# Transformer layer: windowed attention with pooling mixer, then routed mixture of experts

A Trainium2 kernel in raw Bass, and a series of changes to it. Each change is traced through the code, then its result is given.

The kernel normalises 512 tokens and 16 meta rows, transposes them on the tensor engine, projects them, and runs block attention with sinks over four passes of 128 queries beside a pooling mixer. It then adds the residual, picks the top 4 of 32 experts per token, and loops over rounds and experts, gathering up to `CAP` rows, running gate, up and down matmuls, and scatter-adding the results into `sums`. Each engine has its own program. Counting semaphores order them: an instruction raises one with `then_inc`, and a reader waits for a running total with `wait_ge`. On the vector engine the helper `then` also waits for the instruction just issued; the eight PSUM banks are shared by all phases.

## The inputs

The reference program's inputs, by name, type and shape:

~~~text
x: float32 [1, 512, 1024]
meta_tokens: float32 [16, 1024]
norm_mix_g: float32 [1, 1024]
w_in: float32 [1, 1024, 1280]
b_in: float32 [1, 1280]
attn_sinks: float32 [1, 8]
w_pool: float32 [1, 4, 128, 128]
pool_scale: float32 [1, 512]
w_out: float32 [1, 1024, 1024]
norm_ffn_g: float32 [1, 1024]
w_router: float32 [1, 1024, 32]
b_router: float32 [1, 32]
w_gate: float32 [1, 32, 1024, 1024]
b_gate: float32 [1, 32, 1024]
w_up: float32 [1, 32, 1024, 1024]
b_up: float32 [1, 32, 1024]
w_down: float32 [1, 32, 1024, 1024]
b_down: float32 [1, 32, 1024]
norm_final_g: float32 [1024]
~~~

## The kernel

This version passes the check below. Parts that the changes do not touch are left out, as marked.

~~~python
from contextlib import ExitStack
import concourse.bass as bass
from concourse import mybir
F32 = mybir.dt.float32
BF16 = mybir.dt.bfloat16
F32R = mybir.dt.float32r
U32 = mybir.dt.uint32
I32 = mybir.dt.int32
ALU = mybir.AluOpType
ACT = mybir.ActivationFunctionType
AX = mybir.AxisListType
P = 128
D = 1024
KC = D // P
SEQ = 512
NT = SEQ // P
META = 16
HD = 64
SCALE = HD ** -0.5
HEADS = 8
HALF = HEADS // 2
PREV = 64 + META
KEYS = PREV + P
NG = 4
POOL_WINDOWS = (2, 4, 8, 16)
NE = 32
TOPK = 4
CAP = 96
ROUNDS = -(-SEQ // CAP)
LIMIT, ALPHA = 7.0, 1.702
EPS = 1e-5
NEG = -1e30
FAR = 1.0e6
UNROLL = 4
BODIES = NE // UNROLL
SPLIT = 5
UNITS = 6
COLS = 512
AHEAD = 2
NEP = NE + AHEAD
FIRST_SUMS = 32
def build(nc, a, out):
    ctx = ExitStack()
    with ctx:
        def sb(name, shape, dt=F32):
            return ctx.enter_context(nc.sbuf_tensor(name, shape, dt))
        def lent(name, shape, dt=F32):
            with nc.sbuf_tensor(name, shape, dt) as t:
                return t
        def sem(name):
            return ctx.enter_context(nc.semaphore(name))
        normed_rows = nc.dram_tensor("normed_rows", (SEQ, D), F32).ap()
        sums = nc.dram_tensor("sums", (SEQ + CAP, D), F32).ap()
# ... lines 54 to 68 left out
        diffT = ring[1][:, 4 * SEQ:8 * SEQ].rearrange("p (c n) -> p c n", c=4)
        probs = ring[2][:, 0:HEADS * KEYS].rearrange("p (h k) -> p h k", h=HEADS)
        o = HEADS * KEYS
        probsT_rows = [ring[2][:, o:o + 1024]]
        o += 1024
        L = META + SEQ
# ... lines 75 to 145 left out
        VG_MIX, VG_FFN, VB_Q, VB_K, VB_P, V_SCALE = 0, 8, 16, 20, 21, 25
# ... lines 147 to 186 left out
        bank = [ctx.enter_context(nc.psum_tensor(f"bank{i}", [P, 512], F32)) for i in range(8)]
# ... lines 188 to 225 left out
        def col(v, n):
            return vec[:, v:v + n]
        def spread(ap, n):
            return ap.unsqueeze(2).to_broadcast([ap.shape[0], ap.shape[1], n])
        weight = [a["w_gate"], a["w_up"], a["w_gate"], a["w_up"], a["w_down"], a["w_down"]]
        which_half = [0, 0, 1, 1, 0, 1]
        def unit_src(at, u):
            c = which_half[u] * COLS
            whole = weight[u][0].rearrange("e d n -> (e d n)")
            return whole[bass.ds(at, D * D)].rearrange("(k p n) -> p k n", p=P, n=D)[:, :, c:c + COLS]
        def half_unit(ap, p):
            return ap[:, p * (KC // 2) * COLS:(p + 1) * (KC // 2) * COLS]
        block = ctx.enter_context(nc.Block())
        @block.sync
        def _(sp):
# ... lines 241 to 258 left out
            start = sp.alloc_register("unit_start")
            def load(e, u, wait=None):
                if wait is not None:
                    sp.reg_mul(start, e, D * D)
                    sp.reg_sub(start, start, COLS)
                    at = sp.snap(start, min_val=D * D - COLS, max_val=(NE - 1) * D * D - COLS) + COLS
                    freed(u, wait)
                else:
                    at = e * D * D
                sp.dma_start(slot[u], unit_src(at, u)).then_inc(weights_in[u], 16)
            def freed(u, A):
                if u >= 4:
                    sp.wait_ge(down_ready, A * 2 + (6 - u))
                else:
                    sp.wait_ge(gate_ready if u % 2 == 0 else up_ready, A * 2 + (1 + u // 2))
# ... lines 274 to 308 left out
        def _(pool):
# ... lines 310 to 336 left out
            for c in range(2):
                pool.dma_start(sums[SEQ:SEQ + CAP, c * (D // 2):(c + 1) * (D // 2)].rearrange("p (c n) -> p c n", c=2),
                               zeros[:].unsqueeze(1).to_broadcast([CAP, 2, D // 4])).then_inc(sums_landed, 16)
            g.tensor_scalar(minus_from[:], minus_from[:], 0.0, -1.0, ALU.is_ge, ALU.mult).then_inc(bias_step, 1)
            for i in range(3):
                g.affine_select(out=part_of[:], in_=part_of[:], compare_op=ALU.not_equal, fill=1.0, base=-i * NE,
                                pattern=[[-1, NE + 1]], channel_multiplier=1).then_inc(bias_step, 1)
                pool.wait_ge(bias_step, 2 + i)
            pool.wait_ge(bias_in, 16 * 9)
            g.tensor_scalar(bias_raw[:, D:2 * D], bias_raw[:, D:2 * D], 1.0, None, ALU.add).then_inc(bias_step, 1)
            pool.wait_ge(bias_step, 5)
            for i in range(2):
# ... lines 349 to 352 left out
                pool.wait_ge(bias_step, 7 + 3 * i)
                g.tensor_tensor(bias_raw, bias_raw, bias_parts[:], ALU.add).then_inc(bias_step, 1)
                pool.wait_ge(bias_step, 8 + 3 * i)
            g.tensor_copy(bias_parts[:], bias_raw).then_inc(parts_set, 1)
# ... lines 357 to 365 left out
            def pace_step(i):
                g.tensor_tensor(pace[0:1, i:i + 1], steps[0:1, 0:1], steps[0:1, 0:1], ALU.add)
            def gather(j, I):
                pool.wait_ge(place_set, I + 1)
                pace_step(j % UNROLL)
                g.indirect_dma_start(out=x_rows[j % 2], out_offset=None, in_=normed_rows,
                                     in_offset=bass.IndirectOffsetOnAxis(ap=from_row[0:CAP, j % UNROLL:j % UNROLL + 1],
                                                                         axis=0)
                                     ).then_inc(gathered[j % 2], 16)
            def stage_bias(e, j):
                g.tensor_copy(bias_row[:, j % 2, :], part_of[:, bass.ds(e, 1)].to_broadcast([3 * NE, CAP])
                              ).then_inc(bias_set, 1)
            with pool.Fori(0, rounds) as r:
# ... lines 379 to 381 left out
                with pool.Fori(0, BODIES) as b:
                    for j in range(UNROLL):
                        gather(j + AHEAD, r * NEP + b * UNROLL + (j + AHEAD))
                        stage_bias(b * UNROLL + (j + 1), j + 1)
                        A = r * NE + b * UNROLL + j
# ... lines 387 to 389 left out
                        g.indirect_dma_start(out=sums, out_offset=bass.IndirectOffsetOnAxis(
                                                 ap=to_row[0:CAP, j:j + 1], axis=0),
                                             in_=y_rows[j % 2], in_offset=None,
                                             compute_op=ALU.add).then_inc(sums_landed, 16)
                pool.wait_ge(bias_set, (r + 1) * (NE + 1))
                pace_step(2 * UNROLL)
        @block.scalar
        def _(act):
            s = nc.scalar
            for t in range(NT + 1):
                n = P if t < NT else META
                if t < NT:
                    act.wait_ge(x_in[t], 16)
                    s.activation(xn[:, t, :], hx[:, t, :], ACT.Square, accum_out=sq[:, t:t + 1]).then_inc(squared, 1)
                else:
                    act.wait_ge(meta_in, 16)
                    s.activation(meta_n, meta_x, ACT.Square, accum_out=sq[0:META, t:t + 1]).then_inc(squared, 1)
                act.wait_ge(var_set, t + 1)
                s.activation(rstd[0:n, t:t + 1], rstd[0:n, t:t + 1], ACT.Sqrt).then_inc(rooted, 1)
            b_in = a["b_in"][0]
            act.dma_start(bv, b_in[640:768].partition_broadcast(P)).then_inc(consts_in, 16)
            act.dma_start(sinks[:], a["attn_sinks"][0].partition_broadcast(P)).then_inc(consts_in, 16)
            act.dma_start(b_router[:], a["b_router"][0].partition_broadcast(P)).then_inc(consts_in, 16)
            act.dma_start(w_router[:], a["w_router"][0].rearrange("(k p) n -> p k n", p=P)).then_inc(consts_in, 16)
# ... lines 414 to 417 left out
            def split_high_part(i):
                high, whole, _ = parts_of[i]
                for p in range(2):
                    s.activation(half_unit(high, p), half_unit(whole, p), ACT.Copy).then_inc(split_high, 1)
            act.wait_ge(u_set, 2 * NT)
            split_high_part(0)
            act.wait_ge(wq_in, 16)
            split_high_part(1)
            act.wait_ge(vecs_set, 1)
            act.wait_ge(proj, 1)
            s.activation(kT, bank[0][:, 0:SEQ], ACT.Identity, bias=col(VB_K, 1)).then_inc(proj_set, 1)
            act.wait_ge(proj, 2)
            s.activation(k_prev[:, 0, 64:PREV], bank[5][:, 0:META], ACT.Identity, bias=col(VB_K, 1))
            for c in range(NG):
                i = s.activation(pT[:, c, 0:META], bank[5][:, META * (1 + c):META * (2 + c)], ACT.Identity,
                                 bias=col(VB_P + c, 1))
            i.then_inc(proj_set, 1)
            split_high_part(2)
            for c in range(4):
                act.wait_ge(proj, 4 + c)
                s.activation(qT[:, c, :], bank[1 + c][:], ACT.Identity, bias=col(VB_Q + c, 1)).then_inc(proj_set, 1)
            for m in range(NT):
                act.wait_ge(max_set, m + 1)
                for h in range(HEADS):
                    s.activation(probs[:, h, :], bank[h // 2][:, (h % 2) * KEYS:(h % 2 + 1) * KEYS], ACT.Exp,
                                 bias=negm[:, h:h + 1], scale=SCALE, accum_out=den[:, h:h + 1])
                s.activation(sink_e[:], sink_e[:], ACT.Exp).then_inc(exp_set, 1)
                act.wait_ge(proj, 8 + m)
                s.activation(pT[:, m, META:], bank[4][:], ACT.Identity, bias=col(VB_P + m, 1)).then_inc(p_set, 1)
                for g in range(2):
                    act.wait_ge(probs_T, 2 * m + g + 1)
                    s.activation(probsT_own[g], bank[6 if g == 0 else 1][:].rearrange("p (h q) -> p h q", h=4),
                                 ACT.Copy).then_inc(probsT_set[g], 1)
            for g in range(NG):
                act.wait_ge(pooled, g + 1)
                s.activation(mixT[:, 4 + g, :], bank[2 + g][:], ACT.Copy, scale=col(V_SCALE + g, 1)).then_inc(pooled_set, 1)
            def high_part(u, A, buffer, first=False):
                for p in range(2):
                    if p == 0:
                        act.wait_ge(weights_in[u], A * 16 + 16)
                        act.wait_ge(high_used, A * SPLIT + (u + 1))
                        if not first:
                            act.wait_ge(low_set, A * (2 * SPLIT) + (2 * u - 2))
                    s.activation(half_unit(high_of[buffer], p), half_unit(ring[u], p), ACT.Copy
                                 ).then_inc(high_set, 1)
            for t in range(NT):
                if t == NT - 1:
                    act.wait_ge(mixed, NT)
                    s.activation(den[:], den[:], ACT.Copy).then_inc(high_used, 2)
                    high_part(0, 0, 0, True)
                act.wait_ge(h_set, t + 1)
                s.activation(normed[:, t, :], hx[:, t, :], ACT.Square, accum_out=sq[:, t:t + 1]).then_inc(squared, 1)
                act.wait_ge(var_set, 6 + t)
                s.activation(rstd[:, t:t + 1], rstd[:, t:t + 1], ACT.Sqrt).then_inc(rooted, 1)
            act.dma_start(sums[0:SEQ, :].rearrange("(t p) d -> p t d", p=P), hx[:]).then_inc(sums_set, 16)
            act.wait_ge(xn_set, 9)
            act.dma_start(normed_rows.rearrange("(t p) d -> p t d", p=P), normed[:, :, :]).then_inc(normed_stored, 16)
            high_part(1, 0, 1, True)
            act.wait_ge(top_set, 1)
            s.activation(top_e[:], top_e[:], ACT.Exp).then_inc(top_exp, 1)
            s.activation(sink_e[:], sink_e[:], ACT.Copy).then_inc(y_scaled, 1)
            act.wait_ge(rounds_set, 1)
            rounds = act.value_load(rounds_i[0:1, 0:1], min_val=1, max_val=ROUNDS)
            with act.Fori(0, rounds) as r:
                with act.Fori(0, BODIES) as b:
                    for j in range(UNROLL):
                        A = r * NE + b * UNROLL + j
                        def sigmoid(h):
                            act.wait_ge(gate_capped, A * 2 + (h + 1))
                            s.activation(glu_t[:, h * COLS:(h + 1) * COLS], gate_t[:, h * COLS:(h + 1) * COLS],
                                         ACT.Sigmoid, scale=ALPHA).then_inc(sigmoids, 1)
                        def actT_out(h):
                            act.wait_ge(act_T, A * 2 + (h + 1))
                            for dst in (actT, act_high):
                                i = s.activation(dst[:, 4 * h:4 * h + 4, :],
                                                 bank[6 + h][:, 0:4 * CAP].rearrange("p (k n) -> p k n", k=4), ACT.Copy)
                            i.then_inc(actT_set, 1)
# ... lines 495 to 502 left out
                        for i, h in enumerate((1, 0)):
# ... lines 504 to 506 left out
                            s.activation(y_rows[j % 2][:, h * COLS:(h + 1) * COLS], bank[4 + h][0:CAP, :], ACT.Copy,
                                         scale=gate_c[0:CAP, j:j + 1]).then_inc(y_scaled, 1)
                        high_part(1, A + 1, j % 2)
            for t in range(NT):
                act.wait_ge(final_in[t], 16)
                s.activation(normed[:, t, :], hx[:, t, :], ACT.Square, accum_out=sq[:, t:t + 1]).then_inc(squared, 1)
                act.wait_ge(var_set, 10 + t)
                s.activation(rstd[:, t:t + 1], rstd[:, t:t + 1], ACT.Sqrt).then_inc(rooted, 1)
        @block.vector
        def _(dve):
            v = nc.vector
            seq = [0]
            def then(ins):
                seq[0] += 1
                ins.then_inc(dve_seq, 1)
                dve.wait_ge(dve_seq, seq[0])
            def norm(t, done, src, dst, n=P, weight=None):
                dve.wait_ge(squared, done + 1)
                v.tensor_scalar(rstd[0:n, t:t + 1], sq[0:n, t:t + 1], 1.0 / D, EPS, ALU.mult, ALU.add).then_inc(var_set, 1)
                dve.wait_ge(rooted, done + 1)
                then(v.reciprocal(rstd[0:n, t:t + 1], rstd[0:n, t:t + 1]))
                if weight is not None:
                    v.scalar_tensor_tensor(out=dst, in0=src, scalar=rstd[0:n, t:t + 1], in1=weight, op0=ALU.mult,
                                           op1=ALU.mult).then_inc(out_set, 1)
                else:
                    v.tensor_scalar(dst, src, rstd[0:n, t:t + 1], None, ALU.mult).then_inc(xn_set, 1)
            v.memset(block_of[:], 0.0)
            then(v.memset(unseen[:], 0.0))
            for q in (0, 64):
                v.memset(block_of[q:q + 1, 0:64], 1.0)
                v.memset(block_of[q + 32:q + 33, 64:128], 1.0)
                v.memset(unseen[q:q + 1, :, PREV + 64:KEYS], NEG)
                v.memset(unseen[q + 32:q + 33, :, 0:64], NEG)
                v.memset(unseen[q:q + 1, 0, 0:64], NEG)
            dve.wait_ge(vecs_T, 1)
            v.tensor_copy(vec[:, 0:29], bank[7][:, 0:29]).then_inc(vecs_set, 1)
            dve.wait_ge(vecs_set, 1)
            def u_out(t):
                for h in range(2):
                    dve.wait_ge(u_T, 2 * t + h + 1)
                    v.tensor_tensor(uT[:, 4 * h:4 * h + 4, t * P:(t + 1) * P],
                                    bank[(2 * t + h) % 4][:].rearrange("p (k n) -> p k n", k=4),
                                    spread(col(VG_MIX + 4 * h, 4), P), ALU.mult).then_inc(u_set, 1)
            for t in range(NT):
                norm(t, t, hx[:, t, :], xn[:, t, :])
                if t:
                    u_out(t - 1)
            norm(NT, NT, meta_x, meta_n, META)
            u_out(NT - 1)
            dve.wait_ge(u_T, 2 * NT + 1)
            v.tensor_tensor(uT_meta, bank[4][:, 0:KC * META].rearrange("p (k n) -> p k n", k=KC),
                            spread(col(VG_MIX, KC), META), ALU.mult).then_inc(u_set, 1)
            def split_low_part(i):
                high, whole, low = parts_of[i]
                for p in range(2):
                    dve.wait_ge(split_high, 2 * i + p + 1)
                    v.tensor_tensor(half_unit(low, p), half_unit(whole, p), half_unit(high, p), ALU.subtract
                                    ).then_inc(split_low, 1)
            split_low_part(0)
            split_low_part(1)
            v.memset(k_prev[:, 0, 0:64], 0.0)
            v.memset(v_prev[0:64, 0, :], 0.0)
            dve.wait_ge(proj_set, 2)
            for m in range(1, NT):
                v.tensor_copy(k_prev[:, m, 0:64], kT[:, m * P - 64:m * P])
                v.tensor_copy(k_prev[:, m, 64:PREV], k_prev[:, 0, 64:PREV])
            dve.wait_ge(proj, 3)
            dve.wait_ge(consts_in, 16 * 5)
            then(v.tensor_tensor(v_own, bank[6][:].rearrange("p (m n) -> p m n", m=NT),
                                 bv.unsqueeze(1).to_broadcast([P, NT, P]), ALU.add))
            for m in range(NT):
                v.tensor_tensor(v_prev[64:PREV, m, :], bank[5][0:META, 128:256], bv[0:META, :], ALU.add)
                if m:
                    i = v.tensor_copy(v_prev[0:64, m, :], v_own[64:128, m - 1, :])
            i.then_inc(v_set, 1)
            split_low_part(2)
            def pool_windows(g):
                dve.wait_ge(p_set, g + 1)
                src, w, lo = pT[:, g, :], 1, 0
                for i in range(g + 1):
                    dst = wsum[i % 2]
                    then(v.tensor_tensor(dst[:, lo + w:L], src[:, lo + w:L], src[:, lo:L - w], ALU.add))
                    src, lo, w = dst, lo + w, 2 * w
                v.scalar_tensor_tensor(out=diffT[:, g, :], in0=src[:, META:L], scalar=1.0 / POOL_WINDOWS[g],
                                       in1=pT[:, g, META:L], op0=ALU.mult, op1=ALU.subtract).then_inc(diff_set, 1)
            def mix_out_of(m):
                dve.wait_ge(attended, m + 1)
                v.tensor_copy(mixT[:, 0:4, m * P:(m + 1) * P], bank[7][:].rearrange("p (c q) -> p c q", c=4)
                              ).then_inc(mix_set, 1)
            for m in range(NT):
                dve.wait_ge(scored, m + 1)
                for i in range(4):
                    ins = v.tensor_reduce(mx[:, 2 * i:2 * i + 2],
                                          bank[i][:, 0:2 * KEYS].rearrange("p (h k) -> p h k", h=2), AX.X, ALU.max)
                then(ins)
                then(v.scalar_tensor_tensor(out=mx[:], in0=mx[:], scalar=SCALE, in1=sinks[:], op0=ALU.mult, op1=ALU.max))
                if m:
                    dve.wait_ge(exp_set, m)
                v.tensor_tensor(sink_e[:], sinks[:], mx[:], ALU.subtract)
                v.tensor_scalar(negm[:], mx[:], -1.0, None, ALU.mult).then_inc(max_set, 1)
                if m:
                    mix_out_of(m - 1)
                    pool_windows(m - 1)
                dve.wait_ge(exp_set, m + 1)
                then(v.tensor_tensor(den[:], den[:], sink_e[:], ALU.add))
                then(v.reciprocal(den[:], den[:]))
                v.tensor_tensor(probs[:], probs[:], spread(den[:], KEYS), ALU.mult).then_inc(probs_set, 1)
                for g in range(2):
                    dve.wait_ge(probs_T, 2 * m + g + 1)
                    v.tensor_copy(probsT_prev[g], bank[5 if g == 0 else 0][0:PREV, :].rearrange("p (h q) -> p h q", h=4)
                                  ).then_inc(probsT_set[g], 1)
            mix_out_of(NT - 1)
            pool_windows(NG - 1)
            def low_part(u, A, buffer, pieces=(0, 1)):
                for p in pieces:
                    dve.wait_ge(high_set, A * (2 * SPLIT) + (2 * u + p + 1))
                    v.tensor_tensor(half_unit(ring_low[u], p), half_unit(ring[u], p), half_unit(high_of[buffer], p),
                                    ALU.subtract).then_inc(low_set, 1)
            def residual(t):
                dve.wait_ge(mixed, t + 1)
                for h in range(2):
                    i = v.tensor_tensor(hx[:, t, h * 512:(h + 1) * 512], bank[2 * t + h][:],
                                        hx[:, t, h * 512:(h + 1) * 512], ALU.add)
                i.then_inc(h_set, 1)
            def f_out(t):
                for h in range(2):
                    dve.wait_ge(f_T, 2 * t + h + 1)
                    v.tensor_tensor(fT[:, 4 * h:4 * h + 4, t * P:(t + 1) * P],
                                    bank[2 * t + h][:].rearrange("p (k n) -> p k n", k=4),
                                    spread(col(VG_FFN + 4 * h, 4), P), ALU.mult).then_inc(f_set, 1)
            def top4(t):
                dve.wait_ge(routed, t + 1)
                then(v.scalar_tensor_tensor(out=logits[:, t, :], in0=bank[2 * t][:, 0:NE], scalar=rstd[:, t:t + 1],
                                            in1=b_router[:], op0=ALU.mult, op1=ALU.add))
                then(v.max(top[:, t, :], logits[:, t, :]))
                then(v.max_index(top_at[:, t, :], top[:, t, :], logits[:, t, :]))
            for t in range(NT):
                residual(t)
# ... lines 645 to 658 left out
            v.tensor_tensor(top_e[:], top[:, :, 0:TOPK], top[:, :, 0:1].to_broadcast([P, NT, TOPK]),
                            ALU.subtract).then_inc(top_set, 1)
            then(v.tensor_copy(top_f[:], top_at[:]))
            def over_experts(ap):
                return ap.unsqueeze(3).to_broadcast([P, NT, TOPK, NE])
            then(v.tensor_tensor(chosen, iota_exp[:].unsqueeze(1).unsqueeze(1).to_broadcast([P, NT, TOPK, NE]),
                                 over_experts(top_f[:, :, 0:TOPK]), ALU.is_equal))
            then(v.tensor_reduce(mask[:], chosen.rearrange("p t k e -> p t e k"), AX.X, ALU.add))
            v.tensor_copy(mask_b[:], mask[:]).then_inc(mask_set, 1)
            dve.wait_ge(mask_set, 1)
# ... lines 669 to 690 left out
            def mark(e):
                v.tensor_tensor(hot[:], iota_cap[:].unsqueeze(1).to_broadcast([P, NT, CAP]),
                                ranks[:, :, bass.ds(e, 1)].to_broadcast([P, NT, CAP]), ALU.is_equal)
                v.tensor_copy(place_in[:, :, 2:5], gate_parts[:, :, bass.ds(e * 3, 3)]).then_inc(hot_set, 1)
            def places(j, I):
                dve.wait_ge(place_ready, I + 1)
                j = j % UNROLL
                src = bank[7][0:CAP, 4 * CAP:4 * CAP + 6]
                v.tensor_reduce(token_f[0:CAP], src[:, 0:2], AX.X, ALU.add)
                v.tensor_reduce(gate_c[0:CAP, j:j + 1], src[:, 2:5], AX.X, ALU.add)
                v.tensor_scalar(to_f[0:CAP], src[:, 5:6], spare[0:CAP, 1:2], spare[0:CAP, 0:1],
                                ALU.mult, ALU.add).then_inc(ranks_moved, 1)
            def places_end(j, n):
                dve.wait_ge(ranks_moved, n)
                j = j % UNROLL
                v.tensor_copy(from_row[0:CAP, j:j + 1], token_f[0:CAP])
                v.tensor_tensor(to_row[0:CAP, j:j + 1], to_f[0:CAP], token_f[0:CAP], ALU.add).then_inc(place_set, 1)
            def x_out(n):
                for h in range(2):
                    k = slice(4 * h, 4 * h + 4)
                    dve.wait_ge(x_T, n + h + 1)
                    v.tensor_tensor(x_f[:, k, :], bank[7 - h][:, 0:4 * CAP].rearrange("p (k n) -> p k n", k=4),
                                    spread(col(VG_FFN + 4 * h, 4), CAP), ALU.mult).then_inc(xf_set, 1)
                for h in range(2):
                    k = slice(4 * h, 4 * h + 4)
# ... lines 716 to 723 left out
            with dve.Fori(0, rounds) as r:
                v.tensor_scalar(ranks[:], ranks[:], -float(CAP), None, ALU.add).then_inc(ranks_moved, 1)
                dve.wait_ge(ranks_moved, r * (NEP + 1) + 1)
                dve.wait_ge(sums_landed, r * (16 * NE) + FIRST_SUMS)
# ... lines 728 to 732 left out
                with dve.Fori(0, BODIES) as b:
                    for j in range(UNROLL):
                        A = r * NE + b * UNROLL + j
                        def cap_gate(h):
                            dve.wait_ge(gate_ready, A * 2 + (h + 1))
                            v.tensor_scalar(gate_t[:, h * COLS:(h + 1) * COLS], bank[2 * h][0:CAP, :], LIMIT, None,
                                            ALU.min).then_inc(gate_capped, 1)
                        def activate(h):
                            c = slice(h * COLS, (h + 1) * COLS)
                            dve.wait_ge(sigmoids, A * 2 + (h + 1))
                            v.tensor_tensor(glu_t[:, c], gate_t[:, c], glu_t[:, c], ALU.mult).then_inc(glu_set, 1)
                            dve.wait_ge(up_ready, A * 2 + (h + 1))
                            v.tensor_scalar(up_t[:, c], bank[2 * h + 1][0:CAP, :], LIMIT + 1.0, None, ALU.min
                                            ).then_inc(up_capped, 1)
                            dve.wait_ge(up_capped, A * 2 + (h + 1))
                            v.scalar_tensor_tensor(out=act_t[:, c], in0=up_t[:, c], scalar=1.0 - LIMIT,
                                                   in1=glu_t[:, c], op0=ALU.max, op1=ALU.mult).then_inc(act_set, 1)
                        def act_rest(h):
                            dve.wait_ge(actT_set, A * 2 + (h + 1))
                            k = slice(4 * h, 4 * h + 4)
                            v.tensor_tensor(act_low[:, k, :], actT[:, k, :], act_high[:, k, :], ALU.subtract
                                            ).then_inc(act_low_set, 1)
                        mark(b * UNROLL + (j + AHEAD))
# ... lines 756 to 774 left out
                    dve.wait_ge(g_final_in, 16)
                norm(t, 2 * NT + 1 + t, hx[:, t, :], normed[:, t, :], weight=g_final)
        @block.tensor
        def _(pe):
            mm = nc.tensor.matmul
            def tr(dst, src):
                return mm(dst, src, ident[0:src.shape[0], 0:src.shape[0]], start=True, stop=True, is_transpose=True)
            pe.wait_ge(consts_set, 2)
            pe.wait_ge(vec_in, 16 * 5)
            tr(bank[7][:, 0:29], vec_rows[0:29, :]).then_inc(vecs_T, 1)
            for t in range(NT):
                pe.wait_ge(xn_set, t + 1)
                if t >= 2:
                    pe.wait_ge(u_set, 2 * (t - 1))
                for h in range(2):
                    for k in range(4):
                        i = tr(bank[(2 * t + h) % 4][:, k * P:(k + 1) * P], xn[:, t, (4 * h + k) * P:(4 * h + k + 1) * P])
                    i.then_inc(u_T, 1)
            pe.wait_ge(xn_set, NT + 1)
            for k in range(KC):
                i = tr(bank[4][:, k * META:(k + 1) * META], meta_n[:, k * P:(k + 1) * P])
            i.then_inc(u_T, 1)
            pe.wait_ge(u_set, 2 * NT + 1)
            pe.wait_ge(vecs_set, 1)
            def project(dst, lhs, rhs):
                for k in range(KC):
                    i = mm(dst, lhs(k), rhs(k), start=k == 0, stop=k == KC - 1)
                return i
            def project_split(dst, w, c):
                for k in range(KC):
                    for of_w, of_u in ((0, 0), (1, 0), (0, 1)):
                        i = mm(dst, w[of_w][:, k, c * P:(c + 1) * P], u_parts[of_u][:, k, :],
                               start=k == 0 and of_w + of_u == 0, stop=k == KC - 1 and of_u == 1)
                return i
            pe.wait_ge(wkv_in, 16)
            project(bank[0][:, 0:SEQ], lambda k: wkv[:, k, 0:128], lambda k: uT[:, k, :]).then_inc(proj, 1)
            pe.wait_ge(wp_in, 16)
            project(bank[5][:, 0:META], lambda k: wkv[:, k, 0:128], lambda k: uT_meta[:, k, :])
            for c in range(NG):
                project(bank[5][:, META * (1 + c):META * (2 + c)], lambda k: wp[:, k, c * P:(c + 1) * P],
                        lambda k: uT_meta[:, k, :])
            project(bank[5][0:META, 128:256], lambda k: uT_meta[:, k, :], lambda k: wkv[:, k, 128:256]).then_inc(proj, 1)
            for m in range(NT):
                i = project(bank[6][:, m * P:(m + 1) * P], lambda k: uT[:, k, m * P:(m + 1) * P],
                            lambda k: wkv[:, k, 128:256])
            i.then_inc(proj, 1)
            pe.wait_ge(split_low, 4)
            for c in range(4):
                project_split(bank[1 + c][:], wq_parts, c).then_inc(proj, 1)
            pe.wait_ge(proj_set, 6)
            pe.wait_ge(v_set, 1)
            def scores(m):
                if m:
                    pe.wait_ge(probsT_set[1], 2 * m)
                for h in range(HEADS):
                    g, c = divmod(h, HALF)
                    rows = slice(64 * g, 64 * g + 64)
                    dst = bank[h // 2][:, (h % 2) * KEYS:(h % 2 + 1) * KEYS]
                    q = qT[rows, c, m * P:(m + 1) * P]
                    mm(dst, block_of[rows, :], unseen[rows, min(m, 1), :], start=True, stop=False)
                    mm(dst[:, 0:PREV], q, k_prev[rows, m, :], start=False, stop=False)
                    i = mm(dst[:, PREV:KEYS], q, kT[rows, m * P:(m + 1) * P], start=False, stop=True)
                i.then_inc(scored, 1)
            def attend(m, g):
                pe.wait_ge(probsT_set[g], 2 * m + 2)
                for c in range(HALF):
                    dst = bank[7][64 * g:64 * g + 64, c * P:(c + 1) * P]
                    mm(dst, v_prev[0:PREV, m, 64 * g:64 * g + 64], probsT_prev[g][:, c, :], start=True, stop=False)
                    i = mm(dst, v_own[:, m, 64 * g:64 * g + 64], probsT_own[g][:, c, :], start=False, stop=True)
                return i
            scores(0)
            for m in range(NT):
                pe.wait_ge(split_low, 6)
                if m:
                    pe.wait_ge(p_set, m)
                project_split(bank[4][:], wp_parts, m).then_inc(proj, 1)
                pe.wait_ge(probs_set, m + 1)
                for g in range(2):
                    prev, own = (bank[5], bank[6]) if g == 0 else (bank[0], bank[1])
                    for c in range(HALF):
                        tr(prev[0:PREV, c * P:(c + 1) * P], probs[:, HALF * g + c, 0:PREV])
                        i = tr(own[:, c * P:(c + 1) * P], probs[:, HALF * g + c, PREV:KEYS])
                    i.then_inc(probs_T, 1)
                if m:
                    pe.wait_ge(mix_set, m)
                attend(m, 0)
                if m < NT - 1:
                    scores(m + 1)
                attend(m, 1).then_inc(attended, 1)
            for g in range(NG):
                pe.wait_ge(diff_set, g + 1)
                mm(bank[2 + g][:], w_pool[:, g, :], diffT[:, g, :], start=True, stop=True).then_inc(pooled, 1)
            pe.wait_ge(wout_in, 16 * 2)
            pe.wait_ge(mix_set, NT)
            def logits_of(t):
                pe.wait_ge(h_set, t + 1)
                for h in range(2):
                    for k in range(4):
                        i = tr(bank[2 * t + h][:, k * P:(k + 1) * P],
                               hx[:, t, (4 * h + k) * P:(4 * h + k + 1) * P])
                    i.then_inc(f_T, 1)
            def route(t):
                pe.wait_ge(f_set, 2 * t + 2)
                project(bank[2 * t][:, 0:NE], lambda k: fT[:, k, t * P:(t + 1) * P],
                        lambda k: w_router[:, k, :]).then_inc(routed, 1)
# ... lines 880 to 902 left out
            def find(I):
                pe.wait_ge(hot_set, I + 1)
                for t in range(NT):
                    i = mm(bank[7][0:CAP, 4 * CAP:4 * CAP + 6], hot[:, t, :], place_in[:, t, :],
                           start=t == 0, stop=t == NT - 1)
                i.then_inc(place_ready, 1)
            def x_transpose(j, G, I, first=None):
                pe.wait_ge(gathered[j % 2], G * 16 + 16)
                pe.wait_ge(place_set, I)
                for h in range(2):
                    if h and first is not None:
                        pe.wait_ge(actT_set, first)
                    for k in range(4):
                        i = tr(bank[7 - h][:, k * CAP:(k + 1) * CAP], x_rows[j % 2][:, (4 * h + k) * P:(4 * h + k + 1) * P])
                    i.then_inc(x_T, 1)
            per_round = NEP // 2
            with pe.Fori(0, rounds) as r:
# ... lines 920 to 923 left out
                with pe.Fori(0, BODIES) as b:
                    for j in range(UNROLL):
                        A = r * NE + b * UNROLL + j
                        X = r * (NE + 1) + b * UNROLL + j
                        I = r * NEP + b * UNROLL + (j + AHEAD)
                        def bias(dst, kind, half):
                            c = kind * D + half * COLS
                            mm(dst, bias_row[:, j % 2, :], bias_parts[:, c:c + COLS], start=True, stop=False)
                        def act_transpose(h):
                            pe.wait_ge(act_set, A * 2 + (h + 1))
                            for k in range(4):
                                i = tr(bank[6 + h][:, k * CAP:(k + 1) * CAP],
                                       act_t[:, (4 * h + k) * P:(4 * h + k + 1) * P])
                            i.then_inc(act_T, 1)
                        def down(half):
                            for f in range(4 * half, 4 * half + 4):
                                i = mm(bank[5][0:CAP, :], actT[:, f, :], slot[5][:, f, :], start=False, stop=f == KC - 1)
                            if half:
                                i.then_inc(down_ready, 1)
# ... lines 943 to 984 left out
_SHAPE = (1, SEQ, D)
def kernel(**inputs):
# ... lines 987 to 991 left out
    def pairs(x, axis):
        at = [2 * h + g for g in range(2) for h in range(HALF)]
        order = _np.argsort(at)
        parts = _np.split(_np.asarray(x), [HEADS * HD], axis=axis)
        heads = _np.split(parts[0], HEADS, axis=axis)
        return _np.concatenate([heads[i] for i in order] + [parts[1]], axis=axis)
# ... lines 998 to 1000 left out
    for name, x in inputs.items():
        x = _np.ascontiguousarray(x)
        arrays[f"in_{name}"] = x
        args[name] = nc.dram_tensor(f"in_{name}", x.shape, _mybir.dt.from_np(x.dtype), kind="ExternalInput").ap()
    out = nc.dram_tensor("out_0", _SHAPE, _mybir.dt.float32, kind="ExternalOutput").ap()
# ... lines 1006 to 1009 left out
~~~

## The check

Each version is built for the chip and then run in the instruction-level simulator with its race detector on. The run must end, and the outputs must be finite and agree with the reference within bounds. A version can fail by a data race (a PSUM bank conflict among them), a semaphore race, a deadlock, NaN or inf, wrong values, a read of memory that it has not written, or a refusal by the build. The simulator fills memory that was never written with NaN and refuses most reads of bytes that still belong to an earlier tile.

## Change 1, to the kernel above

~~~diff
--- before.py
+++ after.py
@@ -437,11 +437,13 @@
                 act.wait_ge(proj, 4 + c)
                 s.activation(qT[:, c, :], bank[1 + c][:], ACT.Identity, bias=col(VB_Q + c, 1)).then_inc(proj_set, 1)
             for m in range(NT):
-                act.wait_ge(max_set, m + 1)
-                for h in range(HEADS):
-                    s.activation(probs[:, h, :], bank[h // 2][:, (h % 2) * KEYS:(h % 2 + 1) * KEYS], ACT.Exp,
-                                 bias=negm[:, h:h + 1], scale=SCALE, accum_out=den[:, h:h + 1])
-                s.activation(sink_e[:], sink_e[:], ACT.Exp).then_inc(exp_set, 1)
+                for g in range(2):
+                    act.wait_ge(max_set, 2 * m + g + 1)
+                    for h in range(HALF * g, HALF * g + HALF):
+                        s.activation(probs[:, h, :], bank[h // 2][:, (h % 2) * KEYS:(h % 2 + 1) * KEYS], ACT.Exp,
+                                     bias=negm[:, h:h + 1], scale=SCALE, accum_out=den[:, h:h + 1])
+                    heads = slice(HALF * g, HALF * g + HALF)
+                    s.activation(sink_e[:, heads], sink_e[:, heads], ACT.Exp).then_inc(exp_set, 1)
                 act.wait_ge(proj, 8 + m)
                 s.activation(pT[:, m, META:], bank[4][:], ACT.Identity, bias=col(VB_P + m, 1)).then_inc(p_set, 1)
                 for g in range(2):
@@ -551,8 +553,8 @@
                 norm(t, t, hx[:, t, :], xn[:, t, :])
                 if t:
                     u_out(t - 1)
+            u_out(NT - 1)
             norm(NT, NT, meta_x, meta_n, META)
-            u_out(NT - 1)
             dve.wait_ge(u_T, 2 * NT + 1)
             v.tensor_tensor(uT_meta, bank[4][:, 0:KC * META].rearrange("p (k n) -> p k n", k=KC),
                             spread(col(VG_MIX, KC), META), ALU.mult).then_inc(u_set, 1)
@@ -615,6 +617,8 @@
                     dve.wait_ge(probs_T, 2 * m + g + 1)
                     v.tensor_copy(probsT_prev[g], bank[5 if g == 0 else 0][0:PREV, :].rearrange("p (h q) -> p h q", h=4)
                                   ).then_inc(probsT_set[g], 1)
+                if m:
+                    pool_windows(m - 1)
             mix_out_of(NT - 1)
             pool_windows(NG - 1)
             def low_part(u, A, buffer, pieces=(0, 1)):
@@ -790,11 +794,7 @@
                     for k in range(4):
                         i = tr(bank[(2 * t + h) % 4][:, k * P:(k + 1) * P], xn[:, t, (4 * h + k) * P:(4 * h + k + 1) * P])
                     i.then_inc(u_T, 1)
-            pe.wait_ge(xn_set, NT + 1)
-            for k in range(KC):
-                i = tr(bank[4][:, k * META:(k + 1) * META], meta_n[:, k * P:(k + 1) * P])
-            i.then_inc(u_T, 1)
-            pe.wait_ge(u_set, 2 * NT + 1)
+            pe.wait_ge(u_set, 2 * NT)
             pe.wait_ge(vecs_set, 1)
             def project(dst, lhs, rhs):
                 for k in range(KC):
@@ -808,6 +808,11 @@
                 return i
             pe.wait_ge(wkv_in, 16)
             project(bank[0][:, 0:SEQ], lambda k: wkv[:, k, 0:128], lambda k: uT[:, k, :]).then_inc(proj, 1)
+            pe.wait_ge(xn_set, NT + 1)
+            for k in range(KC):
+                i = tr(bank[4][:, k * META:(k + 1) * META], meta_n[:, k * P:(k + 1) * P])
+            i.then_inc(u_T, 1)
+            pe.wait_ge(u_set, 2 * NT + 1)
             pe.wait_ge(wp_in, 16)
             project(bank[5][:, 0:META], lambda k: wkv[:, k, 0:128], lambda k: uT_meta[:, k, :])
             for c in range(NG):
@@ -848,8 +853,8 @@
                 if m:
                     pe.wait_ge(p_set, m)
                 project_split(bank[4][:], wp_parts, m).then_inc(proj, 1)
-                pe.wait_ge(probs_set, m + 1)
                 for g in range(2):
+                    pe.wait_ge(probs_set, 2 * m + g + 1)
                     prev, own = (bank[5], bank[6]) if g == 0 else (bank[0], bank[1])
                     for c in range(HALF):
                         tr(prev[0:PREV, c * P:(c + 1) * P], probs[:, HALF * g + c, 0:PREV])
~~~

The change splits the softmax exponentials and `probs_set` waits by head group on the scalar and tensor engines, moves the meta transposes behind the first projection, and adds a `pool_windows` call. Two things are to be checked: whether the vector engine's increments of `max_set` and `probs_set` reach every awaited `2 * m + g + 1`, and whether each group's `pool_windows` call leaves `diff_set` and `diffT` as its readers expect.

Apart from that call, the vector loop is not touched. Each pass raises `max_set` once, on the write of `negm[:]`, and `probs_set` once, so neither can pass 4 while the new lines await `2 * m + g + 1` up to 8. In pass 0 `max_set` stands at 1. The scalar engine runs group 0, whose `accum_out` fills `den[:, 0:4]`, raises `exp_set` to 1 and parks for `max_set` 2.

The vector engine's `dve.wait_ge(exp_set, m + 1)` asks for 1 and passes. Next comes `then(v.tensor_tensor(den[:], den[:], sink_e[:], ALU.add))` over all eight columns. Columns 4 to 7 were to be filled by the parked group 1, so the add reads memory that has not been written.

`pool_windows(m - 1)` now stands twice in passes 1 to 3. `diff_set` would be at least 5 when `attend(3, 1)` is released, so `pe.wait_ge(diff_set, g + 1)` would no longer guard `diffT[:, 3, :]`. Both calls stand under `if m:`, so the read of `den` in pass 0 is met first.

Verdict: it reads memory that it has not written, or goes out of bounds.

Result: the version read memory that it had not written, or went out of bounds.

~~~text
RuntimeError: Attempt to read data for sbuf tensor den (id: 55) accessed memory that's partially uninitialized
~~~

## Change 2, to the kernel above

~~~diff
--- before.py
+++ after.py
@@ -437,11 +437,13 @@
                 act.wait_ge(proj, 4 + c)
                 s.activation(qT[:, c, :], bank[1 + c][:], ACT.Identity, bias=col(VB_Q + c, 1)).then_inc(proj_set, 1)
             for m in range(NT):
-                act.wait_ge(max_set, m + 1)
-                for h in range(HEADS):
-                    s.activation(probs[:, h, :], bank[h // 2][:, (h % 2) * KEYS:(h % 2 + 1) * KEYS], ACT.Exp,
-                                 bias=negm[:, h:h + 1], scale=SCALE, accum_out=den[:, h:h + 1])
-                s.activation(sink_e[:], sink_e[:], ACT.Exp).then_inc(exp_set, 1)
+                for g in range(2):
+                    act.wait_ge(max_set, 2 * m + g + 1)
+                    for h in range(HALF * g, HALF * g + HALF):
+                        s.activation(probs[:, h, :], bank[h // 2][:, (h % 2) * KEYS:(h % 2 + 1) * KEYS], ACT.Exp,
+                                     bias=negm[:, h:h + 1], scale=SCALE, accum_out=den[:, h:h + 1])
+                    heads = slice(HALF * g, HALF * g + HALF)
+                    s.activation(sink_e[:, heads], sink_e[:, heads], ACT.Exp).then_inc(exp_set, 1)
                 act.wait_ge(proj, 8 + m)
                 s.activation(pT[:, m, META:], bank[4][:], ACT.Identity, bias=col(VB_P + m, 1)).then_inc(p_set, 1)
                 for g in range(2):
@@ -551,8 +553,8 @@
                 norm(t, t, hx[:, t, :], xn[:, t, :])
                 if t:
                     u_out(t - 1)
+            u_out(NT - 1)
             norm(NT, NT, meta_x, meta_n, META)
-            u_out(NT - 1)
             dve.wait_ge(u_T, 2 * NT + 1)
             v.tensor_tensor(uT_meta, bank[4][:, 0:KC * META].rearrange("p (k n) -> p k n", k=KC),
                             spread(col(VG_MIX, KC), META), ALU.mult).then_inc(u_set, 1)
@@ -595,26 +597,33 @@
                               ).then_inc(mix_set, 1)
             for m in range(NT):
                 dve.wait_ge(scored, m + 1)
-                for i in range(4):
-                    ins = v.tensor_reduce(mx[:, 2 * i:2 * i + 2],
-                                          bank[i][:, 0:2 * KEYS].rearrange("p (h k) -> p h k", h=2), AX.X, ALU.max)
-                then(ins)
-                then(v.scalar_tensor_tensor(out=mx[:], in0=mx[:], scalar=SCALE, in1=sinks[:], op0=ALU.mult, op1=ALU.max))
                 if m:
-                    dve.wait_ge(exp_set, m)
-                v.tensor_tensor(sink_e[:], sinks[:], mx[:], ALU.subtract)
-                v.tensor_scalar(negm[:], mx[:], -1.0, None, ALU.mult).then_inc(max_set, 1)
+                    dve.wait_ge(exp_set, 2 * m)
+                for g in range(2):
+                    heads = slice(HALF * g, HALF * g + HALF)
+                    for i in range(2 * g, 2 * g + 2):
+                        ins = v.tensor_reduce(mx[:, 2 * i:2 * i + 2],
+                                              bank[i][:, 0:2 * KEYS].rearrange("p (h k) -> p h k", h=2), AX.X, ALU.max)
+                    then(ins)
+                    then(v.scalar_tensor_tensor(out=mx[:, heads], in0=mx[:, heads], scalar=SCALE, in1=sinks[:, heads],
+                                                op0=ALU.mult, op1=ALU.max))
+                    v.tensor_tensor(sink_e[:, heads], sinks[:, heads], mx[:, heads], ALU.subtract)
+                    v.tensor_scalar(negm[:, heads], mx[:, heads], -1.0, None, ALU.mult).then_inc(max_set, 1)
                 if m:
                     mix_out_of(m - 1)
-                    pool_windows(m - 1)
-                dve.wait_ge(exp_set, m + 1)
-                then(v.tensor_tensor(den[:], den[:], sink_e[:], ALU.add))
-                then(v.reciprocal(den[:], den[:]))
-                v.tensor_tensor(probs[:], probs[:], spread(den[:], KEYS), ALU.mult).then_inc(probs_set, 1)
+                for g in range(2):
+                    heads = slice(HALF * g, HALF * g + HALF)
+                    dve.wait_ge(exp_set, 2 * m + g + 1)
+                    then(v.tensor_tensor(den[:, heads], den[:, heads], sink_e[:, heads], ALU.add))
+                    then(v.reciprocal(den[:, heads], den[:, heads]))
+                    v.tensor_tensor(probs[:, heads, :], probs[:, heads, :], spread(den[:, heads], KEYS), ALU.mult
+                                    ).then_inc(probs_set, 1)
                 for g in range(2):
                     dve.wait_ge(probs_T, 2 * m + g + 1)
                     v.tensor_copy(probsT_prev[g], bank[5 if g == 0 else 0][0:PREV, :].rearrange("p (h q) -> p h q", h=4)
                                   ).then_inc(probsT_set[g], 1)
+                if m:
+                    pool_windows(m - 1)
             mix_out_of(NT - 1)
             pool_windows(NG - 1)
             def low_part(u, A, buffer, pieces=(0, 1)):
@@ -790,11 +799,7 @@
                     for k in range(4):
                         i = tr(bank[(2 * t + h) % 4][:, k * P:(k + 1) * P], xn[:, t, (4 * h + k) * P:(4 * h + k + 1) * P])
                     i.then_inc(u_T, 1)
-            pe.wait_ge(xn_set, NT + 1)
-            for k in range(KC):
-                i = tr(bank[4][:, k * META:(k + 1) * META], meta_n[:, k * P:(k + 1) * P])
-            i.then_inc(u_T, 1)
-            pe.wait_ge(u_set, 2 * NT + 1)
+            pe.wait_ge(u_set, 2 * NT)
             pe.wait_ge(vecs_set, 1)
             def project(dst, lhs, rhs):
                 for k in range(KC):
@@ -808,6 +813,11 @@
                 return i
             pe.wait_ge(wkv_in, 16)
             project(bank[0][:, 0:SEQ], lambda k: wkv[:, k, 0:128], lambda k: uT[:, k, :]).then_inc(proj, 1)
+            pe.wait_ge(xn_set, NT + 1)
+            for k in range(KC):
+                i = tr(bank[4][:, k * META:(k + 1) * META], meta_n[:, k * P:(k + 1) * P])
+            i.then_inc(u_T, 1)
+            pe.wait_ge(u_set, 2 * NT + 1)
             pe.wait_ge(wp_in, 16)
             project(bank[5][:, 0:META], lambda k: wkv[:, k, 0:128], lambda k: uT_meta[:, k, :])
             for c in range(NG):
@@ -848,8 +858,8 @@
                 if m:
                     pe.wait_ge(p_set, m)
                 project_split(bank[4][:], wp_parts, m).then_inc(proj, 1)
-                pe.wait_ge(probs_set, m + 1)
                 for g in range(2):
+                    pe.wait_ge(probs_set, 2 * m + g + 1)
                     prev, own = (bank[5], bank[6]) if g == 0 else (bank[0], bank[1])
                     for c in range(HALF):
                         tr(prev[0:PREV, c * P:(c + 1) * P], probs[:, HALF * g + c, 0:PREV])
~~~

The change splits the softmax by head group on three engines, moves `pool_windows(m - 1)` to the end of each pass, and moves the meta transposes behind the first projection. Two things are to be checked: whether `pool_windows(NG - 1)` writes `wsum` only after the preceding call's last read of it, and whether `meta_n` and `bank[4]` stay valid until `uT_meta` is formed.

`pool_windows(g)` closes each sum with `then`, but its last instruction, the `v.scalar_tensor_tensor` into `diffT`, only raises `diff_set`. For g = 2 the sums go to `wsum[0]`, `wsum[1]`, `wsum[0]`, so that last instruction reads `wsum[0][:, 16:528]`. Calls 0, 1 and 2 are separated by the `then` steps of the next pass. Between call 2 and call 3 stands only `mix_out_of(NT - 1)`, which waits for `attended` at 4. That needs `probsT_set[1]` at 8, raised by a vector copy ahead of call 2.

Call 3 then waits for `p_set` and writes `wsum[0][:, 1:528]`. The last vector completion waited for is call 2's third `then`, so the read is unordered against this write. The Trainium skill's "VectorE: DVE Perf Modes" says the drain is no data-visibility fence. It measures reads after writes; for this write after a read, the detector's rule is what breaks.

`bank[4]` holds: `u_T` 9 follows the transposes of `meta_n`, `u_set` 9 follows `uT_meta`, and the tensor engine waits for it before its next matmul.

Verdict: it fails with a data race.

Result: the version failed with a data race.

~~~text
RaceCondition: Single-core race (core 0)
WRITE(ring2) without proper synchronization with prior op READ(ring2) which is DVE instruction #143, but this WRITE is only synchronized with DVE instructions through #142.
Prior Instruction I-1229 : DVE TensorScalarPtr wait:S[dve_seq]>=45 out=[dt.float32@ring1_set+3072:[[4096, 128], [1, 512]]] in=[dt.float32@ring2_set+2704:[[4096, 128], [1, 512]], 0.125, dt.float32@work_1_set+1072:[[4096, 128], [1, 512]]] op0=AluOpType.mult reverse0=False op1=AluOpType.subtract reverse1=False apply_transpose=False is_tensor_scalar_addr=False is_scalar_tensor_tensor=True is_tensor_tensor_scan=False negate_second_output=False  update:S[diff_set]++1
[cut]
~~~

## Change 3, to the kernel above

~~~diff
--- before.py
+++ after.py
@@ -551,8 +551,8 @@
                 norm(t, t, hx[:, t, :], xn[:, t, :])
                 if t:
                     u_out(t - 1)
+            u_out(NT - 1)
             norm(NT, NT, meta_x, meta_n, META)
-            u_out(NT - 1)
             dve.wait_ge(u_T, 2 * NT + 1)
             v.tensor_tensor(uT_meta, bank[4][:, 0:KC * META].rearrange("p (k n) -> p k n", k=KC),
                             spread(col(VG_MIX, KC), META), ALU.mult).then_inc(u_set, 1)
@@ -582,6 +582,8 @@
             split_low_part(2)
             def pool_windows(g):
                 dve.wait_ge(p_set, g + 1)
+                if g:
+                    dve.wait_ge(diff_set, g)
                 src, w, lo = pT[:, g, :], 1, 0
                 for i in range(g + 1):
                     dst = wsum[i % 2]
@@ -595,26 +597,33 @@
                               ).then_inc(mix_set, 1)
             for m in range(NT):
                 dve.wait_ge(scored, m + 1)
-                for i in range(4):
-                    ins = v.tensor_reduce(mx[:, 2 * i:2 * i + 2],
-                                          bank[i][:, 0:2 * KEYS].rearrange("p (h k) -> p h k", h=2), AX.X, ALU.max)
-                then(ins)
-                then(v.scalar_tensor_tensor(out=mx[:], in0=mx[:], scalar=SCALE, in1=sinks[:], op0=ALU.mult, op1=ALU.max))
                 if m:
-                    dve.wait_ge(exp_set, m)
-                v.tensor_tensor(sink_e[:], sinks[:], mx[:], ALU.subtract)
-                v.tensor_scalar(negm[:], mx[:], -1.0, None, ALU.mult).then_inc(max_set, 1)
+                    dve.wait_ge(exp_set, 2 * m)
+                for g in range(2):
+                    heads = slice(HALF * g, HALF * g + HALF)
+                    for i in range(2 * g, 2 * g + 2):
+                        ins = v.tensor_reduce(mx[:, 2 * i:2 * i + 2],
+                                              bank[i][:, 0:2 * KEYS].rearrange("p (h k) -> p h k", h=2), AX.X, ALU.max)
+                    then(ins)
+                    then(v.scalar_tensor_tensor(out=mx[:, heads], in0=mx[:, heads], scalar=SCALE, in1=sinks[:, heads],
+                                                op0=ALU.mult, op1=ALU.max))
+                    v.tensor_tensor(sink_e[:, heads], sinks[:, heads], mx[:, heads], ALU.subtract)
+                    v.tensor_scalar(negm[:, heads], mx[:, heads], -1.0, None, ALU.mult).then_inc(max_set, 1)
                 if m:
                     mix_out_of(m - 1)
-                    pool_windows(m - 1)
-                dve.wait_ge(exp_set, m + 1)
-                then(v.tensor_tensor(den[:], den[:], sink_e[:], ALU.add))
-                then(v.reciprocal(den[:], den[:]))
-                v.tensor_tensor(probs[:], probs[:], spread(den[:], KEYS), ALU.mult).then_inc(probs_set, 1)
+                for g in range(2):
+                    heads = slice(HALF * g, HALF * g + HALF)
+                    dve.wait_ge(exp_set, 2 * m + g + 1)
+                    then(v.tensor_tensor(den[:, heads], den[:, heads], sink_e[:, heads], ALU.add))
+                    then(v.reciprocal(den[:, heads], den[:, heads]))
+                    v.tensor_tensor(probs[:, heads, :], probs[:, heads, :], spread(den[:, heads], KEYS), ALU.mult
+                                    ).then_inc(probs_set, 1)
                 for g in range(2):
                     dve.wait_ge(probs_T, 2 * m + g + 1)
                     v.tensor_copy(probsT_prev[g], bank[5 if g == 0 else 0][0:PREV, :].rearrange("p (h q) -> p h q", h=4)
                                   ).then_inc(probsT_set[g], 1)
+                if m:
+                    pool_windows(m - 1)
             mix_out_of(NT - 1)
             pool_windows(NG - 1)
             def low_part(u, A, buffer, pieces=(0, 1)):
@@ -790,11 +799,7 @@
                     for k in range(4):
                         i = tr(bank[(2 * t + h) % 4][:, k * P:(k + 1) * P], xn[:, t, (4 * h + k) * P:(4 * h + k + 1) * P])
                     i.then_inc(u_T, 1)
-            pe.wait_ge(xn_set, NT + 1)
-            for k in range(KC):
-                i = tr(bank[4][:, k * META:(k + 1) * META], meta_n[:, k * P:(k + 1) * P])
-            i.then_inc(u_T, 1)
-            pe.wait_ge(u_set, 2 * NT + 1)
+            pe.wait_ge(u_set, 2 * NT)
             pe.wait_ge(vecs_set, 1)
             def project(dst, lhs, rhs):
                 for k in range(KC):
@@ -808,6 +813,11 @@
                 return i
             pe.wait_ge(wkv_in, 16)
             project(bank[0][:, 0:SEQ], lambda k: wkv[:, k, 0:128], lambda k: uT[:, k, :]).then_inc(proj, 1)
+            pe.wait_ge(xn_set, NT + 1)
+            for k in range(KC):
+                i = tr(bank[4][:, k * META:(k + 1) * META], meta_n[:, k * P:(k + 1) * P])
+            i.then_inc(u_T, 1)
+            pe.wait_ge(u_set, 2 * NT + 1)
             pe.wait_ge(wp_in, 16)
             project(bank[5][:, 0:META], lambda k: wkv[:, k, 0:128], lambda k: uT_meta[:, k, :])
             for c in range(NG):
@@ -848,8 +858,8 @@
                 if m:
                     pe.wait_ge(p_set, m)
                 project_split(bank[4][:], wp_parts, m).then_inc(proj, 1)
-                pe.wait_ge(probs_set, m + 1)
                 for g in range(2):
+                    pe.wait_ge(probs_set, 2 * m + g + 1)
                     prev, own = (bank[5], bank[6]) if g == 0 else (bank[0], bank[1])
                     for c in range(HALF):
                         tr(prev[0:PREV, c * P:(c + 1) * P], probs[:, HALF * g + c, 0:PREV])
~~~

The change splits the softmax by head group on the vector and tensor engines, makes `pool_windows` later and dependent on `diff_set`, and moves the meta transposes behind the first projection. Two things are to be checked: whether the scalar engine's increments of `exp_set` reach every awaited `2 * m + g + 1`, and whether all eight heads of `negm` and `sink_e` are written before its `max_set` wait lets it read them.

The scalar loop is untouched: one `exp_set` increment per pass, after all eight heads, four in total. The vector engine now awaits up to 8. In pass 0 its group 1 wants `exp_set` 2, which scalar pass 1 gives. That pass lies behind `probs_T` 2, which needs `probs_set` 2, which group 1 itself raises. The circle is closed, but it bites only after the scalar engine's pass 0 exponentials.

The vector engine first raises `max_set` after writing `negm[:, 0:4]`. `act.wait_ge(max_set, m + 1)` asks for 1 and then releases heads 0 to 7. Head 4 reads `bank[h // 2]`, which is `bank[2]`, and `negm[:, 4:5]`. The vector instruction directly behind that increment is group 1's `v.tensor_reduce` of `bank[2]`, and `max_set` at 1 says nothing of its completion.

Both engines therefore read `bank[2]` on all 128 partitions with no order between them. The Trainium skill's "PSUM — Partial Sum Buffer" counts read against read as a collision that returns wrong data. The upper halves of `negm` and `sink_e` are equally unordered, but are written further down the vector queue.

Verdict: it fails with a data race.

Result: the version failed with a data race.

~~~text
PsumBankConflict: PSUM bank conflict (core 0): Activation READ(bank2) and the earlier DVE READ(bank2) both use PSUM bank 2, partitions 0-31, and nothing orders them: the earlier instruction is DVE instruction #65 and engine Activation is only synchronized with DVE instructions through #64. Two engines may not access one 2048-byte PSUM bank within the same 32-partition quadrant at the same time, reads included and whether or not their bytes overlap (here partitions 0-127 on DVE and 0-127 on Activation): the bank is one single-ported RAM per partition and the hardware does not arbitrate. On trn2 the NEFF runs to completion and NRT reports TRAINIUM_NC_ERROR_TYPE_PSUM_COLLISION (NRT_EXEC_COMPLETED_WITH_ERR, code 1004), a colliding read can return corrupted data and a colliding Activation or DVE write is mostly dropped; measured for every pairing of a PE write, an Activation read or write and a DVE read or write in one block, clean across quadrants and across banks. Order the two with a semaphore wait, or put them on different banks. (neuron-cc's scheduler fences such pairs, in a pass concourse does not run; Tile serializes the accesses to each PSUM bank.)
[cut]
~~~
